# A change to a kernel

A Trainium2 kernel in raw Bass. Each change is traced through the code before it is run; then its result is given, and at the end why.

## The inputs

From the reference program:

~~~python
D_MODEL = 1024
BATCH = 1
SEQ = 512
DEPTH = 2
DEC_BATCH = 1
DEC_SEQ = 64
PAST_LEN = 128
CHUNK = 64
N_MIXERS = 2
N_POOL_LAYERS = (DEPTH + 1) // N_MIXERS
N_MLSTM_LAYERS = DEPTH // N_MIXERS
POOL_WINDOWS = (2, 4, 8, 16)
POOL_GROUPS = len(POOL_WINDOWS)
POOL_GROUP_WIDTH = D_MODEL // POOL_GROUPS
POOL_HIST = max(POOL_WINDOWS) - 1
MLSTM_HEADS = 4
MLSTM_DQK = D_MODEL // (2 * MLSTM_HEADS)
MLSTM_DV = D_MODEL // MLSTM_HEADS
MLSTM_QK = MLSTM_HEADS * MLSTM_DQK
MLSTM_V = MLSTM_HEADS * MLSTM_DV
MLSTM_IN = 2 * MLSTM_QK + 2 * MLSTM_V + 2 * MLSTM_HEADS
D_FF = 2816
EPS = 1e-6
kernel_name = 'pool_mlstm_macaron_stream_step'
_drawn_inputs = setup_inputs
def setup_inputs(seed: int = 0) -> dict:
    key = jax.random.key(seed)
    ks = jax.random.split(key, 24)
    f32 = jnp.float32
    def nrm(k, shape, scale):
        return jax.random.normal(k, shape, f32) * scale
    b_f = jnp.broadcast_to(jnp.linspace(3.0, 6.0, MLSTM_HEADS, dtype=f32), (N_MLSTM_LAYERS, MLSTM_HEADS))
    return {
        'x_prompt': nrm(ks[0], (BATCH, SEQ, D_MODEL), 1.0),
        'x_sample': nrm(ks[1], (DEC_BATCH, DEC_SEQ, D_MODEL), 1.0),
        'state_pool': nrm(ks[2], (N_POOL_LAYERS, DEC_BATCH, POOL_HIST, D_MODEL), 1.0),
        'state_mlstm_C': nrm(ks[3], (N_MLSTM_LAYERS, DEC_BATCH, MLSTM_HEADS, MLSTM_DV, MLSTM_DQK), 0.1),
        'state_mlstm_n': nrm(ks[4], (N_MLSTM_LAYERS, DEC_BATCH, MLSTM_HEADS, MLSTM_DQK), 0.1),
        'state_mlstm_m': nrm(ks[5], (N_MLSTM_LAYERS, DEC_BATCH, MLSTM_HEADS), 0.5),
        'norm_ffn1': 1.0 + nrm(ks[6], (DEPTH, D_MODEL), 0.05),
        'ffn1_w_in': nrm(ks[7], (DEPTH, D_MODEL, 2 * D_FF), D_MODEL ** -0.5),
        'ffn1_w_out': nrm(ks[8], (DEPTH, D_FF, D_MODEL), D_FF ** -0.5),
        'norm_mix': 1.0 + nrm(ks[9], (DEPTH, D_MODEL), 0.05),
        'pool_w': nrm(ks[10], (N_POOL_LAYERS, POOL_GROUPS, POOL_GROUP_WIDTH, POOL_GROUP_WIDTH), POOL_GROUP_WIDTH ** -0.5),
        'pool_b': nrm(ks[11], (N_POOL_LAYERS, D_MODEL), 0.02),
        'pool_scale': 1.0 + nrm(ks[12], (N_POOL_LAYERS, D_MODEL), 0.1),
        'mlstm_w_in': nrm(ks[13], (N_MLSTM_LAYERS, D_MODEL, MLSTM_IN), D_MODEL ** -0.5),
        'mlstm_b_i': nrm(ks[14], (N_MLSTM_LAYERS, MLSTM_HEADS), 0.1),
        'mlstm_b_f': b_f + nrm(ks[15], (N_MLSTM_LAYERS, MLSTM_HEADS), 0.1),
        'mlstm_norm': 1.0 + nrm(ks[16], (N_MLSTM_LAYERS, MLSTM_V), 0.05),
        'mlstm_w_out': nrm(ks[17], (N_MLSTM_LAYERS, MLSTM_V, D_MODEL), MLSTM_V ** -0.5),
        'norm_ffn2': 1.0 + nrm(ks[18], (DEPTH, D_MODEL), 0.05),
        'ffn2_w_in': nrm(ks[19], (DEPTH, D_MODEL, 2 * D_FF), D_MODEL ** -0.5),
        'ffn2_w_out': nrm(ks[20], (DEPTH, D_FF, D_MODEL), D_FF ** -0.5),
        'norm_final': 1.0 + nrm(ks[21], (D_MODEL,), 0.05),
    }
def setup_inputs(seed=0):
    import zlib
    import numpy as np
    out = dict(_drawn_inputs(seed))
    spreads = {}
    factors = {'state_mlstm_n': 8.0, 'state_mlstm_m': 8.0, 'mlstm_norm': 3.12}
    for name, (base, spread) in spreads.items():
        noise = np.random.default_rng([zlib.crc32(name.encode()), seed]).standard_normal(out[name].shape)
        drawn = base * np.exp(spread * noise) if base else spread * noise
        out[name] = __import__('jax').numpy.asarray(drawn.astype(out[name].dtype))
    for name, factor in factors.items():
        out[name] = (out[name] * factor).astype(out[name].dtype)
    return out
~~~

## The kernel

This version passes the check below. Parts that the changes do not touch are left out, as marked.

~~~python
import concourse.bass as bass
from concourse import mybir
P = 128
D_MODEL = 1024
DT = D_MODEL // P
SEQ, DEC_SEQ = 512, 64
TOK = SEQ + DEC_SEQ
HALF = TOK // 2
D_FF = 2816
# ... lines 10 to 17 stand in the diff
NB = SEQ // CH + 1
EPS = 1e-6
RING, RAW = 4, 2
U_IN, U_OUT = 2 * FT, 3 * DT
FFN_UNITS = U_IN + U_OUT
U_A = 0
U_POOL = U_A + FFN_UNITS
U_B = U_POOL + GROUPS
U_C = U_B + FFN_UNITS
U_M = U_C + FFN_UNITS
N_PROJ = 3 * DT
U_MOUT = U_M + 1 + N_PROJ
U_D = U_MOUT + DT
# ... lines 31 to 39 left out
def encoder_step(nc, a):
# ... lines 41 to 43 left out
    def sb(name, shape, dt=F32, at=None):
        size = 4
        for s in shape[1:]:
            size *= s
        offset = place[0] if at is None else at
        if at is None:
# ... lines 50 to 56 stand in the diff
    w_raw = sb("w_raw", [P, RAW, 8 * P])
    w_hi, w_lo = sb("w_hi", [P, RING, 8 * P], F32R), sb("w_lo", [P, RING, 8 * P], F32R)
    rstd = sb("rstd", [P, TOK])
    rows_at = place[0]
    tmp = sb("tmp", [P, 2, TOK])
    sumsq, sq = sb("sumsq", [P, TOK]), sb("sq", [P, TOK])
    gains = sb("gains", [P, 7, DT])
    vecs = sb("vecs", [P, 3, DT])
    pool_bs = sb("pool_bs", [P, DT])
    mean_w = sb("mean_w", [P, P])
# ... lines 67 to 74 stand in the diff
    mend = sb("mend", [P, 6, HEADS])
    w_write = sb("w_write", [P, NB, HEADS])
    carry = sb("carry", [P, 4, HEADS])
# ... lines 78 to 81 left out
    def over(name, shape):
        size = 4
        for s in shape[1:]:
            size *= s
        offset = cursor[0]
# ... lines 87 to 95 stand in the diff
    k_t = over("k_t", [P, HEADS, TOK])
    v_one = over("v_one", [P, NB, HEADS, DV + 1])
    k_w = over("k_w", [P, NB, HEADS, P])
    og = over("og", [P, DT, TOK])
    m_b = over("m_b", [P, HEADS, TOK])
# ... lines 101 to 108 stand in the diff
    def pair(b):
        return ps[:, b:b + 2, 0:HALF]
    def halves(ap):
        return ap.rearrange("p (h n) -> p h n", h=2)
    def f32(ap):
        return ap.bitcast(F32)
    sem = nc.alloc_semaphore
    raw_landed = [sem(f"raw_landed{s}") for s in range(RAW)]
    hi_split, lo_split, unit_used = sem("hi_split"), sem("lo_split"), sem("unit_used")
    x_landed = [sem(f"x_landed{j}") for j in range(DT)]
    gains_landed, consts_landed = sem("gains_landed"), sem("consts_landed")
    mean_made, consts_made = sem("mean_made"), sem("consts_made")
    x_ready = sem("x_ready")
    u_hi_ready, u_ready = sem("u_hi_ready"), sem("u_ready")
    sq_step, sumsq_ready = sem("sq_step"), sem("sumsq_ready")
    sq_last = sem("sq_last")
    norm_psum, norm_root, rstd_ready = sem("norm_psum"), sem("norm_root"), sem("rstd_ready")
# ... lines 126 to 128 left out
    class Ffn:
        def __init__(self, name, base, norm, u_base, w_in, w_out):
            self.base, self.norm, self.u_base, self.w_in, self.w_out = base, norm, u_base, w_in, w_out
            self.gate_scaled = sem(name + "_gate_scaled")
            self.silu_done = sem(name + "_silu_done")
            self.mul_done = sem(name + "_mul_done")
            self.psum_read = sem(name + "_psum_read")
# ... lines 136 to 149 stand in the diff
    proj_read = sem("proj_read")
    gate_abs, gate_exp, gate_log = sem("gate_abs"), sem("gate_exp"), sem("gate_log")
    rows_ready, enm_row = sem("rows_ready"), sem("enm_row")
    core_psum, dve_took, act_took = sem("core_psum"), sem("dve_took"), sem("act_took")
    ends_ready, factors_ready = sem("ends_ready"), sem("factors_ready")
# ... lines 155 to 159 left out
    var_ready, root_done, scale_ready, h_scaled = (
        sem("var_ready"), sem("root_done"), sem("scale_ready"), sem("h_scaled"))
    og_ready, u_free = sem("og_ready"), sem("u_free")
    y_psum, y_read, y_hi, y_lo = sem("y_psum"), sem("y_read"), sem("y_hi"), sem("y_lo")
    out_tile, out_pool = sem("out_tile"), sem("out_pool")
# ... lines 165 to 170 stand in the diff
               [("vt", 4), ("vt", 5), ("sk", 3)], [("vt", 6), ("sk", 4)], [("vt", 7)]]
    ITEM_AT = [sum(map(len, AFTER_V[:t])) for t in range(10)]
# ... lines 173 to 179 left out
    ROUNDS = [(0, 2, CH), (2, 4, CH), (4, 5, DEC_SEQ)]
# ... lines 181 to 184 left out
    with block as block:
        @block.sync
        def _(sp):
            def load(n, src, i=0, step=0):
                if n >= RAW:
                    sp.wait_ge(lo_split, n - RAW + 1 + step * i)
                sp.dma_start(w_raw[:, n % RAW, 0:src.shape[1]], src).then_inc(raw_landed[n % RAW], 16)
# ... lines 192 to 197 stand in the diff
                        slot = (f.base + s) % RAW
                        sp.dma_start(w_raw[:, slot, :], f.w_in[2 * i + s, :, :]) \
                            .then_inc(raw_landed[slot], 16)
                with sp.Fori(0, DT // 2) as i:
                    for jj in range(2):
                        k = 0
                        for s, size in enumerate(OUT_UNIT):
                            n = f.base + U_IN + 3 * jj + s
                            sp.wait_ge(lo_split, n - RAW + 1 + 6 * i)
                            sp.dma_start(w_raw[:, n % RAW, 0:size * P],
                                         f.w_out[2 * i + jj, :, k * P:(k + size) * P]) \
# ... lines 209 to 214 stand in the diff
            load_ffn(ffn_c)
            load(U_M, a["mlstm_gates"])
# ... lines 217 to 229 left out
            for j in (2, 3, 0, 4, 5, 1, 6, 7):
# ... lines 231 to 234 left out
                sp.dma_start(a["y"][:, j, :], x[:, j, :]).then_inc(stores, 16)
            sp.wait_ge(stores, 16 * DT)
        @block.gpsimd
        def _(pool):
            pool.memset(mean_w[:, :], 1.0 / D_MODEL).then_inc(mean_made, 1)
# ... lines 240 to 259 stand in the diff
                    pool.tensor_tensor(sumsq[:, :], x[:, j, :], x[:, j, :], ALU.mult).then_inc(sq_step, 1)
                    steps[0] += 1
# ... lines 262 to 272 left out
            def squares_after(norm, tiles=DT):
                pool.wait_ge(norm_psum, norm)
                for j in range(tiles):
                    pool.wait_ge(x_ready, DT * norm + j + 1)
                    square(j, tiles - 1)
# ... lines 278 to 319 stand in the diff
                pool.wait_ge(scale_ready, c // 2 + 1)
                pool.tensor_tensor(v_one[0:n, c, :, 0:DV], v_one[0:n, c, :, 0:DV],
# ... lines 322 to 325 left out
            for j in range(N_POOL_OUT):
                pool.wait_ge(rstd_copied, 1)
# ... lines 328 to 337 stand in the diff
                size = unit_blocks(n) * P
                if n >= U_END:
# ... lines 340 to 343 left out
                if n == U_M:
                    src = w_raw[:, n % RAW, 0:64].rearrange("p (k g c) -> p k g c", k=8, g=2)
                    dst = w_hi[:, n % RING, :].rearrange("p (k g c) -> p k g c", k=8, g=4)
                    act.activation(dst[:, :, 0:2, 0:4], src, ACT.Copy).then_inc(hi_split, 1)
                else:
# ... lines 349 to 355 stand in the diff
                act.activation(halves(rstd[:, :]), pair(6), ACT.Sqrt, bias=eps_col[:, :]) \
                    .then_inc(norm_root, 1)
            def last_square(norm):
                act.activation(warm[:, :], eps_col[:, :], ACT.Sqrt)
                act.wait_ge(sumsq_ready, norm + 1)
                act.wait_ge(x_ready, DT * (norm + 1))
                act.activation(sq[:, :], x[:, DT - 1, :], ACT.Square).then_inc(sq_last, 1)
            def root_cols(norm, n):
                act.wait_ge(norm_psum, norm + 1)
                act.activation(rms_col[:, 0:n], ps[:, 5, 0:n], ACT.Sqrt, bias=eps_col[:, :])
                act.activation(rms_col[0:DEC_SEQ, SAMPLE_COL:SAMPLE_COL + 1],
                               ps[0:DEC_SEQ, 5, SAMPLE_COL:SAMPLE_COL + 1], ACT.Sqrt,
                               bias=eps_col[0:DEC_SEQ, :]).then_inc(norm_root, 1)
# ... lines 369 to 400 left out
            act.wait_ge(gains_landed, 16)
            for j in range(DT):
                act.wait_ge(x_landed[j], 16)
# ... lines 404 to 443 stand in the diff
            ffn(ffn_c, 4)
            root(N_MIX)
# ... lines 446 to 492 left out
            for j in range(DT):
# ... lines 494 to 496 left out
                elif middle:
                    c = middle[1]
                    _, L = block_cols(c)
# ... lines 500 to 508 left out
                if j - 1 in BEFORE_ROOT:
# ... lines 510 to 512 left out
                    act.activation(hv[0:L, first:end, :], hv[0:L, first:end, :], ACT.Sqrt,
                                   scale=1.0 / DV, bias=eps_col[0:L, :]).then_inc(root_done, 1)
# ... lines 515 to 517 left out
            act.wait_ge(state_ready, NB)
            act.dma_start(a["c_prompt"], c_st[:, 2, :, :]).then_inc(c_out_done, 16)
# ... lines 520 to 526 stand in the diff
                if j < DT - 1:
                    act.wait_ge(u_free, j + 1)
                act.wait_ge(x_ready, 5 * DT + j + 1)
# ... lines 530 to 540 left out
        def _(dve):
            order = [0]
            def link(ins):
                order[0] += 1
                ins.then_inc(dve_order, 1)
                dve.wait_ge(dve_order, order[0])
            def lo(n, i=0):
# ... lines 548 to 551 left out
                if n == U_M:
                    src = w_raw[:, n % RAW, 0:64].rearrange("p (k g c) -> p k g c", k=8, g=2)
                    parts = [w[:, n % RING, :].rearrange("p (k g c) -> p k g c", k=8, g=4)[:, :, 0:2, 0:4]
                             for w in (w_hi, w_lo)]
                    dve.tensor_tensor(parts[1], src, f32(parts[0]), ALU.subtract).then_inc(lo_split, 1)
                else:
                    dve.tensor_tensor(w_lo[:, n % RING, 0:size], w_raw[:, n % RAW, 0:size],
# ... lines 559 to 566 stand in the diff
                dve.wait_ge(rstd_ready, norm + 1)
# ... lines 568 to 575 stand in the diff
                rstd_of(f.norm)
                def tile(t, i, ahead):
                    used = f.base + 2 * t + RING * i
                    dve.wait_ge(unit_used, used + 1)
# ... lines 580 to 609 left out
            dve.wait_ge(gains_landed, 16)
            for j in range(DT):
                dve.wait_ge(x_landed[j], 16)
# ... lines 613 to 670 stand in the diff
                .then_inc(proj_read, 1)
            last = dve.tensor_tensor(halves(r_a[:, :]), ps[0:4, 4:6, 0:HALF], halves(rstd[0:4, :]), ALU.mult)
            last.then_inc(proj_read, 1)
# ... lines 674 to 700 left out
            def item(kind, n, k):
# ... lines 702 to 706 left out
                elif kind == "mb" and n == HEADS - 1:
# ... lines 708 to 713 left out
                    dve.tensor_tensor(w_write[0:DEC_SEQ, 4, :], cols[0:DEC_SEQ, 36:40], mend[0:DEC_SEQ, 5, :],
                                      ALU.subtract)
                    dve.tensor_tensor(carry[:, 0:3, :], mend[:, 0:3, :], mend[:, 1:4, :], ALU.subtract)
# ... lines 717 to 722 stand in the diff
                        last = dve.scalar_tensor_tensor(probs[0:L, h, c0:c0 + L], m_b[0:L, h, c0:c0 + L],
                                                        cols[0:L, a0 + h:a0 + h + 1], later[0:L, 0:L],
                                                        ALU.subtract, ALU.max)
                    last.then_inc(expo_ready, 1)
# ... lines 727 to 744 left out
            def chunk(kind, c):
                _, L = block_cols(c)
# ... lines 747 to 782 left out
            for j in range(DT):
# ... lines 784 to 792 left out
                    variance(BEFORE_ROOT.index(j))
                if j - 1 in BEFORE_ROOT:
# ... lines 795 to 801 stand in the diff
                b = 4 + 2 * (j % 2)
                dve.wait_ge(y_psum, j + 1)
# ... lines 804 to 808 left out
                dve.scalar_tensor_tensor(tmp[:, j % 2, SEQ:TOK], ps[:, b + 1, 0:DEC_SEQ], vecs[:, 2, j:j + 1],
                                         og[:, j, SEQ:TOK], ALU.mult, ALU.mult).then_inc(y_read, 1)
                if j >= 1:
                    y_low(j - 1)
            y_low(DT - 1)
# ... lines 814 to 827 stand in the diff
            for c in range(NB):
                _, L = block_cols(c)
# ... lines 830 to 837 left out
        def _(pe):
            def block_mm(n, kk, k, bank, first, last):
                w_h, w_l = (w[:, n % RING, kk * P:(kk + 1) * P] for w in (w_hi, w_lo))
                m_h, m_l = k
                for p, (w, m) in enumerate(((w_h, m_h), (w_h, m_l), (w_l, m_h))):
                    for h in range(2):
                        mm = pe.matmul(ps[:, bank + h, 0:HALF], w, m[:, h * HALF:(h + 1) * HALF],
                                       start=first and p == 0, stop=last and p == 2)
                return mm
            def u_tile(k):
                return u_hi[:, k, :], u_lo[:, k, :]
            def project(n, bank, i=0, ready=None, base=0, middle=None, each=None):
                pe.wait_ge(lo_split, n + 1 + RING * i)
                for k in range(DT):
                    if ready is not None:
                        pe.wait_ge(ready, base + k + 1)
                    mm = block_mm(n, k, u_tile(k), bank, k == 0, k == DT - 1)
                    if k == DT - 1:
                        mm.then_inc(unit_used, 1)
                    elif each is not None:
                        mm.then_inc(each, 1)
                    if k == 3 and middle:
                        middle()
            def norm(n):
                pe.wait_ge(sumsq_ready, n + 1)
                for h in range(2):
                    mm = pe.matmul(ps[:, 6 + h, 0:HALF], mean_w[:, :], sumsq[:, h * HALF:(h + 1) * HALF],
                                   start=True, stop=True)
# ... lines 866 to 872 stand in the diff
                    pe.matmul(ps[0:L, 5, col:col + 1], sumsq[:, c0:c0 + L], mean_w[:, 0:1],
# ... lines 874 to 879 stand in the diff
                    if ahead:
                        ahead(k)
                    pe.wait_ge(ready, base + k + 1)
                    for s in range(2):
                        if k == 0:
                            pe.wait_ge(lo_split, n + s + 1)
                        mm = block_mm(n + s, k, u_tile(k), bank + 2 * s, k == 0, k == DT - 1)
# ... lines 887 to 906 stand in the diff
                        project(f.base + 2 * t, 4 * t, i)
                        project(f.base + 2 * t + 1, 4 * t + 2, i)
                with pe.Fori(0, DT // 4) as i:
                    for jj in range(4):
                        pe.wait_ge(f.psum_read, FT - 1)
                        pe.wait_ge(x_ready, DT * (f.norm + 1) + (4 * i + jj - 1 if jj else 3 * i))
                        k = 0
                        for s, size in enumerate(OUT_UNIT):
                            n = f.base + U_IN + 3 * jj + s
                            pe.wait_ge(lo_split, n + 1 + 3 * 4 * i)
                            for kk in range(size):
                                if jj == 0:
                                    pe.wait_ge(f.h_ready, k + 1)
                                mm = block_mm(n, kk, (h_hi[:, k, :], h_lo[:, k, :]), 2 * (jj % 2),
                                              k == 0, k == FT - 1)
                                k += 1
                            mm.then_inc(unit_used, 1)
            pe.wait_ge(mean_made, 1)
            for _ in range(18):
# ... lines 926 to 946 stand in the diff
                if g > 2:
# ... lines 948 to 1049 left out
            for c in range(NB):
# ... lines 1051 to 1053 left out
                while t < c0 + L:
                    h = t // HALF
                    e = min(c0 + L, (h + 1) * HALF)
                    mm = pe.matmul(ps[:, 6 + h, t - h * HALF:e - h * HALF], mean_w[0:L, :],
                                   diag[0:L, c, t - c0:e - c0], start=True, stop=True)
                    t = e
# ... lines 1060 to 1065 stand in the diff
    import numpy as np
    import concourse.bacc as bacc
# ... lines 1068 to 1076 left out
    gains = np.stack([f1[0], mx[0], f2[0], f1[1], mx[1], f2[1], np.asarray(norm_final)], 1)
    vecs = np.stack([np.asarray(v)[0] for v in (pool_b, pool_scale, mlstm_norm)], 1)
# ... lines 1079 to 1084 stand in the diff
        "gains": _tiles(gains).transpose(0, 2, 1),
        "vecs": _tiles(vecs).transpose(0, 2, 1),
# ... lines 1087 to 1120 left out
~~~

## The check

Each version is built for the chip and then run in the instruction-level simulator with its race detector on. The run must end, and the outputs must be finite and agree with the reference within bounds. A version can fail by a data race, a semaphore race, a deadlock, NaN or inf, wrong values, a read of memory that it has not written, or a refusal by the build. The simulator fills memory that was never written with NaN and refuses most reads of bytes that still belong to an earlier tile. The race detector takes semaphore waits and drains, with what follows from them, as order. Queue order serves between TensorE's matmuls and transposes, except in the row-tile case below; on another engine it does not order a compute instruction's write after an earlier compute instruction's read, whatever the distance. It also counts as data races, when nothing orders them, two engines on one PSUM bank and 32-partition quadrant, reads included; two matmuls from different row tiles of one tiling mode into one bank and quadrant; and two Pool instructions in which different Q7 cores both read or both write the same 16 partitions, the cores being counted from each operand's start partition. A wait on an engine's compute instruction covers its earlier compute instructions. Most reads of SBUF or PSUM bytes last written under another tensor's name are refused, padding included.

## Change 1, to the kernel above

~~~diff
--- before.py
+++ after.py
@@ -10,8 +10,7 @@
 FT = D_FF // P
 HIST = 15
 GROUPS = 4
-EXT = TOK + 2 * HIST
-PROMPT0, SAMPLE0 = HIST, HIST + SEQ + HIST
+IN, NEXT, START, LAST, BAND = 0, 128, 128 + HIST, 128 + 2 * HIST, 128 + 2 * HIST + DEC_SEQ
 HEADS = 4
 DV = 256
 CH = 128
@@ -50,7 +49,7 @@
             place[0] += (size + 31) // 32 * 32
         return nc.alloc_sbuf_tensor_at(name, shape, dt, offset=offset)
     x = sb("x", [P, DT, TOK])
-    u_hi, u_lo = sb("u_hi", [P, DT, TOK], F32R), sb("u_lo", [P, DT, TOK], F32R)
+    u_hi, u_lo = sb("u_hi", [P, DT, TOK + HIST], F32R), sb("u_lo", [P, DT, TOK + HIST], F32R)
     scratch = place[0]
     h_hi, h_lo = sb("h_hi", [P, FT, TOK], F32R), sb("h_lo", [P, FT, TOK], F32R)
     scratch_end = place[0]
@@ -67,8 +66,6 @@
     warm = sb("warm", [P, 1])
     rms_col = sb("rms_col", [P, 40])
     ident = sb("ident", [P, P])
-    later = sb("later", [P, P])
-    corr = sb("corr", [P, GROUPS, 16])
     eps_col, one_col = sb("eps_col", [P, 1]), sb("one_col", [P, 1])
     gate_b, m_first = sb("gate_b", [4, 2]), sb("m_first", [4, 1])
     cols = sb("cols", [P, 44])
@@ -87,9 +84,10 @@
         cursor[0] += (size + 31) // 32 * 32
         assert cursor[0] <= scratch_end, name
         return sb(name, shape, at=offset)
-    ext = over("ext", [P, DT, EXT])
-    win_a, win_p = over("win_a", [P, 2, 2, EXT]), over("win_p", [P, 2, 2, EXT])
+    z = over("z", [P, GROUPS, NB, 2 * P])
     pool_y = over("pool_y", [P, 2, TOK])
+    state = over("state", [P, 2, DT, HIST])
+    bands = sb("bands", [P, GROUPS, BAND], at=rows_at)
     cursor[0] = scratch
     q_t = over("q_t", [P, HEADS, TOK])
     junk = sb("junk", [P, DV], at=cursor[0])
@@ -101,8 +99,11 @@
     probs = over("probs", [P, HEADS, TOK])
     c_st = over("c_st", [P, 3, HEADS, DV + 1])
     sel = over("sel", [4, HEADS, P])
+    later = over("later", [P, P])
     cursor[0] = scratch
     diag = over("diag", [P, NB, P])
+    hist = sb("hist", [P, DT, HIST], at=scratch)
+    assert GROUPS * BAND <= 2 * TOK
     row = [sb(f"row{n}", [4, TOK], at=rows_at + n * TOK * 4) for n in range(4)]
     r_a, r_f, r_e, r_m = row
     ps = nc.alloc_psum_tensor("ps", [P, 8, 512], F32)
@@ -136,14 +137,14 @@
             self.h_hi_ready = sem(name + "_h_hi_ready")
             self.h_ready = sem(name + "_h_ready")
     ffn_a = Ffn("a", U_A, 0, 0, a["ffn1_in"][0], a["ffn1_out"][0])
-    ffn_b = Ffn("b", U_B, 2, 8, a["ffn2_in"][0], a["ffn2_out"][0])
-    ffn_c = Ffn("c", U_C, 3, 16, a["ffn1_in"][1], a["ffn1_out"][1])
-    ffn_d = Ffn("d", U_D, 5, 32, a["ffn2_in"][1], a["ffn2_out"][1])
+    ffn_b = Ffn("b", U_B, 2, 16, a["ffn2_in"][0], a["ffn2_out"][0])
+    ffn_c = Ffn("c", U_C, 3, 24, a["ffn1_in"][1], a["ffn1_out"][1])
+    ffn_d = Ffn("d", U_D, 5, 40, a["ffn2_in"][1], a["ffn2_out"][1])
     N_POOL, N_MIX, N_FINAL = 1, 4, 6
     N_POOL_OUT = 2
-    hist_landed, ext_zero, ext_scaled = sem("hist_landed"), sem("ext_zero"), sem("ext_scaled")
-    pool_win, pool_win_step = sem("pool_win"), sem("pool_win_step")
-    diff_ready, diff_hi, diff_lo = sem("diff_ready"), sem("diff_hi"), sem("diff_lo")
+    hist_hi, hist_lo, bands_landed = sem("hist_hi"), sem("hist_lo"), sem("bands_landed")
+    z_dve, z_act = sem("z_dve"), sem("z_act")
+    state_step, state_made = sem("state_step"), sem("state_made")
     pool_psum, pool_y_ready = sem("pool_psum"), sem("pool_y_ready")
     pool_out_done, m_out_done, c_out_done = sem("pool_out_done"), sem("m_out_done"), sem("c_out_done")
     state_landed, sel_made = sem("state_landed"), sem("sel_made")
@@ -165,6 +166,9 @@
     SAMPLE_COL = 39
     def block_cols(c):
         return c * CH, (CH if c < NB - 1 else DEC_SEQ)
+    def z_place(g, c, rows):
+        bank = 2 if c == NB - 1 else 3 * (g % 2) + c // 2
+        return ps[0:rows, bank, 2 * P * (c % 2):2 * P * (c % 2 + 1)]
     FIRST_UNITS = [0, 4, 6]
     AFTER_V = [[("cols", 0), ("mb", 0)], [("mb", 1), ("mb", 2)], [("mb", 3), ("vt", 0)],
                [("vt", 1), ("sk", 0)], [("vt", 2), ("sk", 1)], [("vt", 3), ("sk", 2)],
@@ -192,6 +196,9 @@
             def load_ffn(f, first=0):
                 for n in range(first):
                     load(f.base + n, f.w_in[n, :, :])
+                if first:
+                    for j in range(2, DT):
+                        sp.dma_start(x[:, j, :], a["x"][:, j, :]).then_inc(x_landed[j], 16)
                 with sp.Fori(first // 2, FT) as i:
                     for s in range(2):
                         sp.wait_ge(lo_split, f.base + s - RAW + 1 + 2 * i)
@@ -209,6 +216,8 @@
                                 .then_inc(raw_landed[n % RAW], 16)
                             k += size
             load_ffn(ffn_a, first=2)
+            sp.wait_ge(ffn_a.h_ready, FT)
+            sp.dma_start(bands[:, :, :], a["bands"]).then_inc(bands_landed, 16)
             for g in range(GROUPS):
                 load(U_POOL + g, a["pool_w"][g, :, :])
             load_ffn(ffn_b)
@@ -240,20 +249,14 @@
             pool.dma_start(vecs[:, :, :], a["vecs"]).then_inc(consts_landed, 16)
             pool.dma_start(gate_b[:, :], a["gate_b"]).then_inc(consts_landed, 16)
             pool.dma_start(m_first[:, :], a["state_m"]).then_inc(consts_landed, 16)
+            pool.dma_start(hist[:, :, :], a["pool_hist"]).then_inc(consts_landed, 16)
             pool.memset(eps_col[:, :], EPS)
             pool.memset(one_col[:, :], 1.0)
             pool.memset(ident[:, :], 0.0)
-            pool.memset(later[:, :], 0.0)
-            for g in range(GROUPS):
-                w = 2 << g
-                for t in range(w - 1):
-                    pool.memset(corr[:, g, t:t + 1], w / (t + 1.0))
             pool.memset(dd[:, :, :], 0.0).then_inc(consts_made, 1)
             pool.wait_ge(consts_made, 1)
             pool.affine_select(out=ident[:, :], in_=ident[:, :], compare_op=ALU.not_equal, fill=1.0,
-                               base=0, pattern=[[-1, P]], channel_multiplier=1)
-            pool.affine_select(out=later[:, :], in_=later[:, :], compare_op=ALU.is_ge, fill=1e30,
-                               base=0, pattern=[[1, P]], channel_multiplier=-1).then_inc(consts_made, 1)
+                               base=0, pattern=[[-1, P]], channel_multiplier=1).then_inc(consts_made, 1)
             steps = [0]
             def square(j, last=DT - 1):
                 if j == 0:
@@ -278,42 +281,32 @@
             for j in range(DT):
                 pool.wait_ge(x_landed[j], 16)
                 square(j)
-            squares_after(1)
-            g = GROUPS - 1
-            pool.wait_ge(norm_psum, 2)
-            pool.memset(ext[:, :, 0:HIST], 0.0).then_inc(ext_zero, 1)
-            pool.dma_start(ext[:, :, PROMPT0 + SEQ:SAMPLE0], a["pool_hist"]).then_inc(hist_landed, 16)
-            pool.wait_ge(ext_scaled, 1)
+            squares_after(1, DT - 1)
             pool.wait_ge(rstd_ready, N_POOL + 1)
-            for j in (2 * g, 2 * g + 1):
-                pool.tensor_tensor(ext[:, j, PROMPT0:PROMPT0 + SEQ], ext[:, j, PROMPT0:PROMPT0 + SEQ],
-                                   rstd[:, 0:SEQ], ALU.mult).then_inc(pool_win_step, 1)
-                pool.tensor_tensor(ext[:, j, SAMPLE0:EXT], ext[:, j, SAMPLE0:EXT],
-                                   rstd[:, SEQ:TOK], ALU.mult).then_inc(pool_win_step, 1)
-            pool.wait_ge(ext_zero, 1)
-            pool.wait_ge(hist_landed, 16)
-            pool.wait_ge(pool_win_step, 4)
-            src, width = ext[:, 2 * g:2 * g + 2, :], 1
-            for s in range(g + 1):
-                dst = win_p[:, s % 2, :, :]
-                lo = 2 * width - 1
-                add = pool.tensor_tensor(dst[:, :, lo:EXT], src[:, :, lo:EXT],
-                                         src[:, :, lo - width:EXT - width], ALU.add)
-                if s < g:
-                    add.then_inc(pool_win_step, 1)
-                    pool.wait_ge(pool_win_step, 5 + s)
-                else:
-                    add.then_inc(pool_win, 1)
-                src, width = dst, 2 * width
+            for s, end in enumerate((SEQ, TOK)):
+                pool.tensor_tensor(state[:, s, :, :], x[:, :, end - HIST:end],
+                                   rms_col[:, 4 + HIST * s:4 + HIST * (s + 1)].unsqueeze(1)
+                                   .to_broadcast([P, DT, HIST]), ALU.mult).then_inc(state_step, 1)
+            pool.wait_ge(state_step, 2)
+            for s in range(2):
+                last = pool.tensor_tensor(state[:, s, :, :], state[:, s, :, :],
+                                          gains[:, N_POOL, :].unsqueeze(2).to_broadcast([P, DT, HIST]), ALU.mult)
+            last.then_inc(state_made, 1)
+            pool.wait_ge(state_made, 1)
+            for s, name in enumerate(("pool_prompt", "pool_sample")):
+                pool.dma_start(a[name], state[:, s, :, :]).then_inc(pool_out_done, 16)
             squares_after(2)
             squares_after(3)
             squares_after(4)
             pool.wait_ge(norm_psum, N_MIX + 1)
+            pool.memset(later[:, :], 0.0)
             pool.memset(sel[:, :, :], 0.0).then_inc(sel_made, 1)
             pool.wait_ge(sel_made, 1)
             pool.affine_select(out=sel[:, :, :], in_=sel[:, :, :], compare_op=ALU.not_equal, fill=1.0,
                                base=0, pattern=[[-1, HEADS], [0, P]], channel_multiplier=1) \
                 .then_inc(sel_made, 1)
+            pool.affine_select(out=later[:, :], in_=later[:, :], compare_op=ALU.is_ge, fill=1e30,
+                               base=0, pattern=[[1, P]], channel_multiplier=-1)
             pool.memset(v_one[:, :, :, DV:DV + 1], 1.0).then_inc(sel_made, 1)
             for c in range(NB):
                 _, n = block_cols(c)
@@ -328,10 +321,9 @@
                 pool.tensor_tensor(x[:, j, :], tmp[:, j, :], rstd[:, :], ALU.mult).then_inc(out_pool, 1)
         @block.scalar
         def _(act):
-            for j in range(DT):
-                act.dma_start(x[:, j, :], a["x"][:, j, :]).then_inc(x_landed[j], 16)
-                if j == 0:
-                    act.dma_start(gains[:, :, :], a["gains"]).then_inc(gains_landed, 16)
+            act.dma_start(x[:, 0, :], a["x"][:, 0, :]).then_inc(x_landed[0], 16)
+            act.dma_start(gains[:, :, :], a["gains"]).then_inc(gains_landed, 16)
+            act.dma_start(x[:, 1, :], a["x"][:, 1, :]).then_inc(x_landed[1], 16)
             act.wait_ge(mean_made, 1)
             act.activation(warm[:, :], mean_w[:, 0:1], ACT.Copy)
             def hi(n, i=0):
@@ -349,7 +341,7 @@
                     act.activation(w_hi[:, n % RING, 0:size], w_raw[:, n % RAW, 0:size], ACT.Copy) \
                         .then_inc(hi_split, 1)
             def u_high(j, norm):
-                act.activation(u_hi[:, j, :], x[:, j, :], ACT.Copy, scale=gains[:, norm, j:j + 1]) \
+                act.activation(u_hi[:, j, 0:TOK], x[:, j, :], ACT.Copy, scale=gains[:, norm, j:j + 1]) \
                     .then_inc(u_hi_ready, 1)
             def root(norm):
                 act.wait_ge(norm_psum, norm + 1)
@@ -404,40 +396,44 @@
                 u_high(j, 0)
                 if j in FIRST_UNITS:
                     hi(FIRST_UNITS.index(j) + 1)
+            act.wait_ge(consts_landed, 64)
+            act.activation(u_hi[:, :, TOK:TOK + HIST], hist[:, :, :], ACT.Copy).then_inc(hist_hi, 1)
             act.wait_ge(consts_made, 2)
-            ffn(ffn_a, None)
-            root(N_POOL)
-            act.wait_ge(x_ready, 2 * DT)
-            for j in (DT - 2, DT - 1):
-                act.activation(ext[:, j, PROMPT0:PROMPT0 + SEQ], x[:, j, 0:SEQ], ACT.Copy,
-                               scale=gains[:, N_POOL, j:j + 1])
-                last = act.activation(ext[:, j, SAMPLE0:EXT], x[:, j, SEQ:TOK], ACT.Copy,
-                                      scale=gains[:, N_POOL, j:j + 1])
-            last.then_inc(ext_scaled, 1)
+            ffn(ffn_a, N_POOL)
+            last_square(N_POOL)
+            root_cols(N_POOL, 4 + 2 * HIST)
             def pool_out(g):
                 for m in range(2):
                     j = 2 * g + m
                     if m == 0:
-                        act.wait_ge(pool_psum, g + 1)
+                        act.wait_ge(pool_psum, 2 * g + 1)
                     else:
-                        act.wait_ge(unit_used, U_POOL + g + 1)
+                        act.wait_ge(pool_psum, 2 * g + 2)
                     if j >= 2:
                         act.wait_ge(x_ready, 2 * DT + j - 1)
-                    act.activation(halves(pool_y[:, m, :]), pair(2 * (j % 2)), ACT.Identity,
+                    act.activation(pool_y[:, m, 0:SEQ], ps[:, 6 + m, :], ACT.Identity,
+                                   scale=vecs[:, 1, j:j + 1], bias=pool_bs[:, j:j + 1])
+                    act.activation(pool_y[:, m, SEQ:TOK], ps[:, 5, 0:DEC_SEQ], ACT.Identity,
                                    scale=vecs[:, 1, j:j + 1], bias=pool_bs[:, j:j + 1]) \
                         .then_inc(pool_y_ready, 1)
                 for m in range(2):
                     act.wait_ge(x_ready, 2 * DT + 2 * g + m + 1)
                     u_high(2 * g + m, 2)
                 hi(U_B + g)
+            act.wait_ge(rstd_ready, N_POOL + 1)
             for g in range(GROUPS):
-                act.wait_ge(diff_ready, g + 1)
-                act.activation(u_hi[:, 2 * g:2 * g + 2, :], tmp[:, :, :], ACT.Copy).then_inc(diff_hi, 1)
-                if g >= 1:
-                    pool_out(g - 1)
-            act.dma_start(a["pool_prompt"], ext[:, :, PROMPT0 + SEQ - HIST:PROMPT0 + SEQ]) \
-                .then_inc(pool_out_done, 16)
-            act.dma_start(a["pool_sample"], ext[:, :, EXT - HIST:EXT]).then_inc(pool_out_done, 16)
+                act.wait_ge(unit_used, U_POOL + g + 1)
+                act.activation(z[0:DEC_SEQ, g, 4, :], z_place(g, 4, DEC_SEQ), ACT.Copy,
+                               scale=rms_col[0:DEC_SEQ, SAMPLE_COL:SAMPLE_COL + 1])
+                act.activation(z[DEC_SEQ:DEC_SEQ + HIST, g, 4, :],
+                               z_place(g, 4, DEC_SEQ + HIST)[DEC_SEQ:DEC_SEQ + HIST, :], ACT.Copy)
+                for c in (2, 3):
+                    last = act.activation(z[:, g, c, :], z_place(g, c, P), ACT.Copy,
+                                          scale=rms_col[:, c:c + 1])
+                last.then_inc(z_act, 1)
+                if g >= 2:
+                    pool_out(g - 2)
+            pool_out(GROUPS - 2)
             pool_out(GROUPS - 1)
             act.wait_ge(pool_out_done, 32)
             ffn(ffn_b, 3)
@@ -520,7 +516,7 @@
             act.dma_start(a["c_sample"], c_st[:, 0, :, :]).then_inc(c_out_done, 16)
             for j in range(DT):
                 act.wait_ge(y_read, j + 1)
-                act.activation(u_hi[:, j, :], tmp[:, j % 2, :], ACT.Copy).then_inc(y_hi, 1)
+                act.activation(u_hi[:, j, 0:TOK], tmp[:, j % 2, :], ACT.Copy).then_inc(y_hi, 1)
             for j in range(DT - 1):
                 hi(U_MOUT + RING + j)
             for j in range(DT):
@@ -559,8 +555,8 @@
                                       f32(w_hi[:, n % RING, 0:size]), ALU.subtract).then_inc(lo_split, 1)
             def u_low(j, norm, count):
                 dve.wait_ge(u_hi_ready, count)
-                dve.scalar_tensor_tensor(u_lo[:, j, :], x[:, j, :], gains[:, norm, j:j + 1],
-                                         f32(u_hi[:, j, :]), ALU.mult, ALU.subtract).then_inc(u_ready, 1)
+                dve.scalar_tensor_tensor(u_lo[:, j, 0:TOK], x[:, j, :], gains[:, norm, j:j + 1],
+                                         f32(u_hi[:, j, 0:TOK]), ALU.mult, ALU.subtract).then_inc(u_ready, 1)
             def rstd_of(norm):
                 dve.wait_ge(norm_root, norm + 1)
                 dve.reciprocal(rstd[:, :], rstd[:, :]).then_inc(rstd_ready, 1)
@@ -568,8 +564,9 @@
             def rstd_cols(norm, n):
                 dve.wait_ge(norm_root, norm + 1)
                 dve.reciprocal(rms_col[:, 0:n], rms_col[:, 0:n])
-                link(dve.reciprocal(rms_col[0:DEC_SEQ, SAMPLE_COL:SAMPLE_COL + 1],
-                                    rms_col[0:DEC_SEQ, SAMPLE_COL:SAMPLE_COL + 1]))
+                dve.reciprocal(rms_col[0:DEC_SEQ, SAMPLE_COL:SAMPLE_COL + 1],
+                               rms_col[0:DEC_SEQ, SAMPLE_COL:SAMPLE_COL + 1]).then_inc(rstd_ready, 1)
+                dve.wait_ge(rstd_ready, norm + 1)
             def scaled(dst, bank):
                 return dve.tensor_tensor(halves(dst), pair(bank), halves(rstd[:, :]), ALU.mult)
             def ffn(f, next_norm, next_u):
@@ -613,58 +610,36 @@
                 u_low(j, 0, j + 1)
                 if j in FIRST_UNITS:
                     lo(FIRST_UNITS.index(j) + 1)
-            dve.wait_ge(consts_landed, 48)
+            dve.wait_ge(consts_landed, 64)
+            dve.wait_ge(hist_hi, 1)
+            dve.tensor_tensor(u_lo[:, :, TOK:TOK + HIST], hist[:, :, :], f32(u_hi[:, :, TOK:TOK + HIST]),
+                              ALU.subtract).then_inc(hist_lo, 1)
             dve.tensor_tensor(pool_bs[:, :], vecs[:, 0, :], vecs[:, 1, :], ALU.mult) \
                 .then_inc(x_ready, DT)
-            ffn(ffn_a, None, 0)
-            rstd_of(N_POOL)
-            dve.wait_ge(consts_made, 2)
+            ffn(ffn_a, N_POOL, 8)
+            rstd_cols(N_POOL, 4 + 2 * HIST)
             def pool_x(g):
                 for m in range(2):
                     j = 2 * g + m
                     dve.wait_ge(pool_y_ready, j + 1)
+                    if j == 0:
+                        dve.wait_ge(state_made, 1)
                     dve.tensor_tensor(x[:, j, :], x[:, j, :], pool_y[:, m, :], ALU.add).then_inc(x_ready, 1)
                 for m in range(2):
-                    u_low(2 * g + m, 2, DT + 2 * g + m + 1)
+                    u_low(2 * g + m, 2, 2 * DT + 2 * g + m + 1)
                 lo(U_B + g)
             for g in range(GROUPS):
-                w = 2 << g
-                if g < GROUPS - 1:
-                    for j in (2 * g, 2 * g + 1):
-                        dve.scalar_tensor_tensor(ext[:, j, PROMPT0:PROMPT0 + SEQ], x[:, j, 0:SEQ],
-                                                 gains[:, N_POOL, j:j + 1], rstd[:, 0:SEQ], ALU.mult, ALU.mult)
-                        last = dve.scalar_tensor_tensor(ext[:, j, SAMPLE0:EXT], x[:, j, SEQ:TOK],
-                                                        gains[:, N_POOL, j:j + 1], rstd[:, SEQ:TOK],
-                                                        ALU.mult, ALU.mult)
-                    link(last)
-                    if g == 0:
-                        dve.wait_ge(ext_zero, 1)
-                        dve.wait_ge(hist_landed, 16)
-                    src, width = ext[:, 2 * g:2 * g + 2, :], 1
-                    for s in range(g + 1):
-                        dst = win_a[:, s % 2, :, :]
-                        first = 2 * width - 1
-                        link(dve.tensor_tensor(dst[:, :, first:EXT], src[:, :, first:EXT],
-                                               src[:, :, first - width:EXT - width], ALU.add))
-                        src, width = dst, 2 * width
-                else:
-                    dve.wait_ge(pool_win, 1)
-                    src = win_p[:, g % 2, :, :]
-                head = src[:, :, PROMPT0:PROMPT0 + w - 1]
-                link(dve.tensor_tensor(head, head,
-                                       corr[:, g, 0:w - 1].unsqueeze(1).to_broadcast([P, 2, w - 1]), ALU.mult))
-                for t0, e0, n in ((0, PROMPT0, SEQ), (SEQ, SAMPLE0, DEC_SEQ)):
-                    last = dve.scalar_tensor_tensor(tmp[:, :, t0:t0 + n], src[:, :, e0:e0 + n], 1.0 / w,
-                                                    ext[:, 2 * g:2 * g + 2, e0:e0 + n], ALU.mult, ALU.subtract)
-                last.then_inc(diff_ready, 1)
-                dve.wait_ge(diff_hi, g + 1)
-                dve.tensor_tensor(u_lo[:, 2 * g:2 * g + 2, :], tmp[:, :, :], f32(u_hi[:, 2 * g:2 * g + 2, :]),
-                                  ALU.subtract).then_inc(diff_lo, 1)
-                if g >= 1:
-                    pool_x(g - 1)
+                dve.wait_ge(unit_used, U_POOL + g + 1)
+                for c in range(2):
+                    last = dve.tensor_scalar(z[:, g, c, :], z_place(g, c, P), rms_col[:, c:c + 1], None,
+                                             ALU.mult)
+                last.then_inc(z_dve, 1)
+                if g >= 2:
+                    pool_x(g - 2)
+            pool_x(GROUPS - 2)
             pool_x(GROUPS - 1)
-            ffn(ffn_b, 3, 16)
-            ffn(ffn_c, 4, 24)
+            ffn(ffn_b, 3, 24)
+            ffn(ffn_c, 4, 32)
             rstd_of(N_MIX)
             dve.wait_ge(unit_used, U_M + 1)
             dve.tensor_tensor(halves(r_f[:, :]), ps[32:36, 4:6, 0:HALF], halves(rstd[32:36, :]), ALU.mult) \
@@ -717,6 +692,8 @@
                     dve.tensor_tensor(carry[:, 3, :], mend[:, 4, :], mend[:, 5, :], ALU.subtract) \
                         .then_inc(ends_ready, 1)
                 elif kind == "sk":
+                    if n == 0:
+                        dve.wait_ge(sel_made, 3)
                     c0, L = block_cols(n)
                     a0 = 4 * n if n < NB - 1 else 36
                     for h in range(HEADS):
@@ -795,7 +772,7 @@
                     head_scale(BEFORE_ROOT.index(j - 1))
             def y_low(j):
                 dve.wait_ge(y_hi, j + 1)
-                dve.tensor_tensor(u_lo[:, j, :], tmp[:, j % 2, :], f32(u_hi[:, j, :]), ALU.subtract) \
+                dve.tensor_tensor(u_lo[:, j, 0:TOK], tmp[:, j % 2, :], f32(u_hi[:, j, 0:TOK]), ALU.subtract) \
                     .then_inc(y_lo, 1)
             dve.wait_ge(m_out_done, 32)
             for j in range(DT):
@@ -814,14 +791,14 @@
             for j in range(DT):
                 if j == DT - 1:
                     for jj in range(DT - 2):
-                        u_low(jj, 5, 4 * DT + jj + 1)
+                        u_low(jj, 5, 5 * DT + jj + 1)
                 dve.wait_ge(unit_used, U_MOUT + j + 1)
                 dve.tensor_tensor(halves(x[:, j, :]), halves(x[:, j, :]), pair(2 * (j % 2)), ALU.add) \
                     .then_inc(x_ready, 1)
                 if j < DT - 1:
                     lo(U_MOUT + RING + j)
             for j in (DT - 2, DT - 1):
-                u_low(j, 5, 4 * DT + j + 1)
+                u_low(j, 5, 5 * DT + j + 1)
             lo(U_MOUT + RING + DT - 1)
             ffn(ffn_d, None, 0)
             rstd_cols(N_FINAL, 4)
@@ -866,7 +843,7 @@
                 mm.then_inc(norm_psum, 1)
             def norm_cols(n):
                 pe.wait_ge(sumsq_ready, n + 1)
-                pe.wait_ge(sq_last, {N_POOL: 1, N_FINAL: 1}[n])
+                pe.wait_ge(sq_last, {N_POOL: 1, N_FINAL: 2}[n])
                 for c in range(NB):
                     c0, L = block_cols(c)
                     col = c if c < NB - 1 else SAMPLE_COL
@@ -874,6 +851,11 @@
                               start=True, stop=False)
                     mm = pe.matmul(ps[0:L, 5, col:col + 1], sq[:, c0:c0 + L], mean_w[:, 0:1],
                                    start=False, stop=True)
+                if n == N_POOL:
+                    for s, end in enumerate((SEQ, TOK)):
+                        at = ps[:, 5, 4 + HIST * s:4 + HIST * (s + 1)]
+                        pe.matmul(at, mean_w[:, :], sumsq[:, end - HIST:end], start=True, stop=False)
+                        mm = pe.matmul(at, mean_w[:, :], sq[:, end - HIST:end], start=False, stop=True)
                 mm.then_inc(norm_psum, 1)
             def project_two(n, bank, ready, base, ahead=None):
                 for k in range(DT):
@@ -887,20 +869,23 @@
                         if k == DT - 1:
                             mm.then_inc(unit_used, 1)
             def ffn(f):
-                for t in range(2):
-                    if t == 0 and f.norm == 0:
-                        project_two(f.base, 0, u_ready, 0)
-                        norm(0)
-                        continue
-                    if t == 0:
-                        pe.wait_ge(x_ready, DT * (f.norm + 1) - 1)
-                    project(f.base + 2 * t, 4 * t, ready=u_ready if t == 0 else None, base=f.u_base)
-                    if t == 0:
-                        norm(f.norm)
-                        pe.wait_ge(x_ready, DT * (f.norm + 1))
-                    else:
-                        pe.wait_ge(norm_root, f.norm + 1)
-                    project(f.base + 2 * t + 1, 4 * t + 2)
+                if f is ffn_a:
+                    project_two(f.base, 0, u_ready, f.u_base)
+                    project(f.base + 2, 4)
+                    norm(f.norm)
+                elif f is ffn_b:
+                    project_two(f.base, 0, u_ready, f.u_base)
+                    norm(f.norm)
+                    project(f.base + 2, 4)
+                else:
+                    pe.wait_ge(x_ready, DT * (f.norm + 1) - 1)
+                    project(f.base, 0, ready=u_ready, base=f.u_base)
+                    norm(f.norm)
+                    pe.wait_ge(x_ready, DT * (f.norm + 1))
+                    project(f.base + 1, 2)
+                    project(f.base + 2, 4)
+                pe.wait_ge(norm_root, f.norm + 1)
+                project(f.base + 3, 6)
                 with pe.Fori(1, FT // 2) as i:
                     for t in range(2):
                         pe.wait_ge(f.psum_read, 2 * i + t - 1)
@@ -926,21 +911,59 @@
                 pe.matmul(ps[:, 7, 0:P], mean_w[:, :], mean_w[:, :], start=True, stop=True)
             pe.wait_ge(consts_made, 2)
             ffn(ffn_a)
-            pe.wait_ge(x_ready, 2 * DT)
-            norm(N_POOL)
-            for g in range(GROUPS):
+            def pool_project(g):
                 pe.wait_ge(lo_split, U_POOL + g + 1)
-                pe.wait_ge(diff_lo, g + 1)
+                pe.wait_ge(u_ready, DT + 2 * g + 2)
+                w_h, w_l = (w[:, (U_POOL + g) % RING, :] for w in (w_hi, w_lo))
+                if g >= 2:
+                    pe.wait_ge(z_dve, g - 1)
+                    pe.wait_ge(z_act, g - 1)
+                for c in range(NB):
+                    if g == 0 and c == NB - 1:
+                        pe.wait_ge(x_ready, 2 * DT)
+                    elif c == NB - 1:
+                        pe.wait_ge(z_act, g)
+                    c0, L = block_cols(c)
+                    if c == NB - 1:
+                        L += HIST
+                    for k in range(2):
+                        u_h, u_l = (u[:, 2 * g + k, c0:c0 + L] for u in (u_hi, u_lo))
+                        for p, (u, w) in enumerate(((u_h, w_h), (u_h, w_l), (u_l, w_h))):
+                            mm = pe.matmul(z_place(g, c, L), u, w[:, 2 * P * k:2 * P * (k + 1)],
+                                           start=k == 0 and p == 0, stop=k == 1 and p == 2)
+                mm.then_inc(unit_used, 1)
+            def pool_windows(g):
+                pe.wait_ge(z_dve, g + 1)
+                pe.wait_ge(z_act, g + 1)
                 for m in range(2):
                     j = 2 * g + m
-                    if j >= 2:
-                        pe.wait_ge(pool_y_ready, j - 1)
-                    for k in range(2):
-                        mm = block_mm(U_POOL + g, 2 * k + m, u_tile(2 * g + k), 2 * (j % 2), k == 0, k == 1)
-                    mm.then_inc((pool_psum, unit_used)[m], 1)
+                    zs = [z[:, g, c, m * P:(m + 1) * P] for c in range(NB - 1)]
+                    pe.matmul(ps[:, 6 + m, 0:HIST], zs[0], bands[:, g, START:LAST], start=True, stop=True)
+                    pe.matmul(ps[:, 6 + m, HIST:CH], zs[0], bands[:, g, IN + HIST:NEXT], start=True, stop=True)
+                    for c in range(1, NB - 1):
+                        pe.matmul(ps[:, 6 + m, c * CH:(c + 1) * CH], zs[c], bands[:, g, IN:NEXT],
+                                  start=True, stop=False)
+                        pe.matmul(ps[:, 6 + m, c * CH:c * CH + HIST], zs[c - 1], bands[:, g, NEXT:START],
+                                  start=False, stop=True)
+                    rows = DEC_SEQ + HIST
+                    if j:
+                        pe.wait_ge(pool_y_ready, j)
+                    pe.matmul(ps[:, 5, 0:DEC_SEQ], z[0:rows, g, NB - 1, m * P:(m + 1) * P],
+                              bands[0:rows, g, LAST:BAND], start=True, stop=True).then_inc(pool_psum, 1)
+            pe.wait_ge(x_ready, 2 * DT - 1)
+            pe.wait_ge(hist_lo, 1)
+            pool_project(0)
+            norm_cols(N_POOL)
+            pool_project(1)
+            pool_project(2)
+            pe.wait_ge(bands_landed, 16)
+            pool_windows(0)
+            pool_project(3)
+            for g in range(1, GROUPS):
+                pool_windows(g)
             ffn(ffn_b)
             ffn(ffn_c)
-            project(U_M, 4, ready=u_ready, base=3 * DT)
+            project(U_M, 4, ready=u_ready, base=4 * DT)
             norm(N_MIX)
             pe.wait_ge(x_ready, 5 * DT)
             for g in range(1, 9):
@@ -1060,6 +1083,20 @@
             mm.then_inc(spread, 1)
 def _tiles(v):
     return v.reshape((DT, P) + v.shape[1:]).swapaxes(0, 1)
+def _bands():
+    import numpy as np
+    bands = np.zeros((P, GROUPS, BAND), np.float32)
+    for g in range(GROUPS):
+        w = 2 << g
+        s, t = np.arange(P)[:, None], np.arange(P)[None, :]
+        inside = (s <= t) & (s > t - w)
+        bands[:, g, IN:NEXT] = inside / w - (s == t)
+        bands[:, g, NEXT:START] = (s > P + t[:, :HIST] - w) / w
+        bands[:, g, START:LAST] = (inside / np.minimum(t + 1, w) - (s == t))[:, :HIST]
+        bands[:DEC_SEQ, g, LAST:BAND] = bands[:DEC_SEQ, g, IN:IN + DEC_SEQ]
+        past = np.arange(-HIST, 0)[:, None]
+        bands[DEC_SEQ:DEC_SEQ + HIST, g, LAST:BAND] = (past > t[:, :DEC_SEQ] - w) / w
+    return bands
 def kernel(x_prompt, x_sample, state_pool, state_mlstm_C, state_mlstm_n, state_mlstm_m, norm_ffn1,
            ffn1_w_in, ffn1_w_out, norm_mix, pool_w, pool_b, pool_scale, mlstm_w_in, mlstm_b_i, mlstm_b_f,
            mlstm_norm, mlstm_w_out, norm_ffn2, ffn2_w_in, ffn2_w_out, norm_final):
@@ -1079,6 +1116,7 @@
     ins = {
         "x": _tiles(np.concatenate([np.asarray(x_prompt)[0], np.asarray(x_sample)[0]]).T),
         "pool_hist": _tiles(np.asarray(state_pool)[0, 0].T),
+        "bands": _bands(),
         "state_c": np.concatenate([np.asarray(state_mlstm_C)[0, 0].transpose(2, 0, 1),
                                    np.asarray(state_mlstm_n)[0, 0].T[:, :, None]], 2),
         "state_m": np.asarray(state_mlstm_m)[0, 0].reshape(HEADS, 1),
~~~

### Trace

1. Hunks in order.
 - Constants: IN=0, NEXT=128, START=143, LAST=158, BAND=222.
 - `u_hi`/`u_lo` widened by 15 columns. `later` and `corr` leave fixed SBUF. New `z`, `state`, `bands`, `hist`; `later` moves to the overlay.
 - `u_base` values, new semaphores and `z_place` (banks 0-4).
 - SP: x tiles 2-7, and a `bands` load.
 - Pool: `hist` load, `state` computation, `later` built late.
 - Act: hist split, `last_square`/`root_cols` for N_POOL, `pool_out` from banks 6, 7, 5, z copies.
 - DVE: `rstd_cols` increments `rstd_ready`, z copies, new counts, a `sel_made` wait.
 - PE: history columns in `norm_cols`, a reordered `ffn`, `pool_project`, `pool_windows`.
 - Host: `_bands`.

2. Overlay space.
 - In bytes: q_t, k_t, m_b and probs 4x9216=36864; v_one 20576 padded; k_w 10240; og 18432; c_st 12352; sel 2048. That is 100512, and `later` brings it to 101024. The scratch is 2x22x576x4=101376, so the assert holds by 352.
 - `bands` is 4x222x4=3552, under the 4608 of tmp.
 - Fixed SBUF grows by 960 and loses 768, net +192. The visible tensors sum to about 212256 against about 212,800 usable. Some small allocations are left out, so the total cannot be formed.

3. `hist` lies at scratch, under h_hi.
 - Its DMA is the fourth on `consts_landed`, and both readers wait for 64, the full sum.
 - Could act overwrite it in ffn_a before DVE reads it? The visible order puts the hist subtraction ahead of DVE's ffn_a work, and h comes from DVE's product. The act lines of `ffn` are left out; `psum_read` names that order. Act's own read is covered too, since DVE waits `hist_hi`.

4. `bands` over tmp.
 - SP waits `ffn_a.h_ready` at FT=22, so every h tile is split before the write. PE waits `bands_landed` at 16.
 - The next tmp writer is ffn_b, whose DVE tile first waits `unit_used` at a ffn_b unit, which follows the windows in PE order. No conflict is printed.

5. Counts.
 - u sets: norm 0 is 1-8, pool 9-16, norm 2 17-24, norm 3 25-32, norm 4 33-40, norm 5 41-48. The bases 0, 16, 24, 40, `base=4 * DT`, next_u values 8, 24, 32, and the 2DT and 5DT `u_low` counts agree.
 - `rstd_ready`: 1, then 2 at N_POOL through `rstd_cols`, 3 to 6, and 7 at the end. DVE's `norm + 1` fits.
 - `sq_last`: 1, then 2.

6. `norm_cols(N_POOL)`.
 - It waits `sumsq_ready` 2, given by seven squared tiles, and `sq_last` 1, tile 7.
 - Bank 5 gets columns 0-3, 39 (64 rows), 4-18 and 19-33. Each start/stop pair closes before the next start, so clearing the bank's bits loses nothing (the Trainium skill, PSUM page).
 - `root_cols` reads 0:34, all written on all partitions. Was bank 5 free? ffn_a's output matmuls waited `h_ready` 22, so the tile 21 read was over.

7. `pool_project`.
 - g=0 writes bank 0 (c=0,1), bank 1 (c=2,3), bank 2 (c=4). The last ffn_a tiles read banks 0-1 (j=6) and 2-3 (j=7). `x_ready` 15 covers the first and 16, waited before c=4, the second.
 - g=1 uses banks 3, 4 and 2; bank 2 waits `z_act` 1. g=2 returns to 0 and 1 after `z_dve` 1 and `z_act` 1. g=3 waits `z_dve` 2 and `z_act` 3.
 - DVE reads only bank 0 or 3, act only 1 or 4 and 2, so the two never share one.
 - Weight columns 256k match the former blocks 2k+m. Sample tokens are 512:591, and 576:591 is the hist split guarded by `hist_lo`.

8. z.
 - 20480 bytes at scratch over old h_hi; writers wait `unit_used` U_POOL+g+1, after ffn_a's matmuls.
 - Rows 64-78 start at partition 64 and are copied unscaled, since the history is already normalized; the others take rms_col.
 - DVE's PSUM source has an SBUF pointer scalar, and act may read PSUM: both legal.

9. `pool_windows`.
 - Bank 6 for g=1 is written before the wait `pool_y_ready` 2. Is it still being read? At j=1 PE waited for 1, which marks act's bank 6 and 5 reads of j=0 done. Bank 7 at j=3 follows the wait for 2 at j=2. Bank 5 waits j each time. The suspicion fails by one step of lag that matches the bank order.
 - 0:15 and 15:128 are separate starts; later chunks add the first 15 columns with start=False on bits just set.

10. Deadlock.
 - PE: project 0, norm, 1, 2, windows 0, project 3, windows 1-3. Act: z 0, 1, 2, `pool_out(0)`, z 3, `pool_out(1)`, then 2 and 3.
 - `pool_out(0)` needs windows 0, which needs z 0 and bands. Its x_ready 17 and 18 come from `pool_x(0)` after DVE's z 2. z 3 needs project 3, which needs z 2. No cycle. Each `hi(U_B+g)` follows the use of its ring slot.

11. `state`.
 - Pool reads x and rms_col after `rstd_ready` 2. DVE's first x add waits `state_made` 1.
 - The in-place product waits `state_step` 2, the DMA waits `state_made`, and act waits `pool_out_done` 32 before ffn_b writes h_hi. State ends at byte 26048, inside h_hi.
 - Column 4+15s+t is the mean over partitions, the same on each, for the right token.

12. PE `ffn`.
 - ffn_b writes banks 0-3 after windows 3 waited z counts of 4. norm(2) writes 6 and 7 after `sumsq_ready` 3, which needs `x_ready` 24, hence `pool_y_ready` 8. That covers bank 5 for unit 2 as well.
 - For ffn_c and ffn_d unit 2 now precedes the `norm_root` wait, but it uses banks 4 and 5, which root does not read. Unit 3 still waits.

13. `later`. Pool waits `norm_psum` 5, after PE's last h_lo read. Its memset is covered by `sel_made` 1. DVE's first `sk` waits 3, posted by the v_one memset after the select.

14. Bands arithmetic.
 - Window sum over w minus identity; the first 15 prompt columns divide by min(t+1, w), as `corr` did; the sample adds past rows with s > t-w. By linearity, applying W first leaves the result the same. Shapes (128,128), (128,15), (64,64) and (15,64) fit.

15. Nothing found breaks. The riskiest new access is the rewriting of banks 5-7 in `pool_windows`, closed by `pe.wait_ge(pool_y_ready, j)`. What remains open is the left-out part of the SBUF total and the left-out `ffn` bodies. A pass is expected.

Verdict before the run: it passes the check (chance of passing: 80 in 100).

### Result

The version passed the check.

## Why change 1 passed

A near version failed with a data race:

~~~text
PsumBankConflict: PSUM bank conflict (core 0): Activation READ(ps) and the earlier PE WRITE(ps) both use PSUM bank 2, partitions 0-31, and nothing orders them: the earlier instruction is PE instruction #3261 and engine Activation is only synchronized with PE instructions through #3232.
Prior Instruction I-4261 :  PE Matmult out=[dt.float32@ps_set+1280:[[4096, 79], [1, 256]]] in=[dt.float32r@w_lo_56_set+1280:[[4096, 128], [1, 256]], dt.float32r@u_hi_50_set+2285:[[4728, 128], [1, 79]]] start_tensor_calc=False stop_tensor_calc=False tile_size=(128, 128) tile_position=(0, 0) 
[cut]
~~~

From that version to this one (the hunks that bear on the fault; 4 others are left out):

~~~diff
--- before.py
+++ after.py
@@ -168,6 +168,6 @@
         return c * CH, (CH if c < NB - 1 else DEC_SEQ)
     def z_place(g, c, rows):
-        at = 2 * P * ((6, 7, 8, 9, 5)[c] if g % 2 else c)
-        return ps[0:rows, at // 512, at % 512:at % 512 + 2 * P]
+        bank = 2 if c == NB - 1 else 3 * (g % 2) + c // 2
+        return ps[0:rows, bank, 2 * P * (c % 2):2 * P * (c % 2 + 1)]
     FIRST_UNITS = [0, 4, 6]
     AFTER_V = [[("cols", 0), ("mb", 0)], [("mb", 1), ("mb", 2)], [("mb", 3), ("vt", 0)],
@@ -424,11 +424,12 @@
             for g in range(GROUPS):
                 act.wait_ge(unit_used, U_POOL + g + 1)
-                for c in (2, 3):
-                    act.activation(z[:, g, c, :], z_place(g, c, P), ACT.Copy, scale=rms_col[:, c:c + 1])
                 act.activation(z[0:DEC_SEQ, g, 4, :], z_place(g, 4, DEC_SEQ), ACT.Copy,
                                scale=rms_col[0:DEC_SEQ, SAMPLE_COL:SAMPLE_COL + 1])
                 act.activation(z[DEC_SEQ:DEC_SEQ + HIST, g, 4, :],
-                               z_place(g, 4, DEC_SEQ + HIST)[DEC_SEQ:DEC_SEQ + HIST, :], ACT.Copy) \
-                    .then_inc(z_act, 1)
+                               z_place(g, 4, DEC_SEQ + HIST)[DEC_SEQ:DEC_SEQ + HIST, :], ACT.Copy)
+                for c in (2, 3):
+                    last = act.activation(z[:, g, c, :], z_place(g, c, P), ACT.Copy,
+                                          scale=rms_col[:, c:c + 1])
+                last.then_inc(z_act, 1)
                 if g >= 2:
                     pool_out(g - 2)
@@ -921,4 +922,6 @@
                     if g == 0 and c == NB - 1:
                         pe.wait_ge(x_ready, 2 * DT)
+                    elif c == NB - 1:
+                        pe.wait_ge(z_act, g)
                     c0, L = block_cols(c)
                     if c == NB - 1:
~~~

The weakest place is PSUM bank 2. `z_place` puts the sample block `c == NB - 1` of every group there, so group g+1 writes the bank from which Activation copies group g.

In the near version group 0's sample block sat at element 1024 and group 1's at 1280. Those are different columns of the same bank. The message shows PE writing 79 rows by 256 columns at 1280, with `u_hi` at 2285 = 3*591+512 (tile 3, group 1), against an Activation read of bank 2. The message does not name the instruction that reads; it is likely the copy of `z_place(0, 4, ...)`.

Group 1 had no wait on `z_act`, because that wait stood only under `g >= 2`. Disjoint columns do not help: the check's rule and the Trainium skill's PSUM page both count bank and quadrant.

The passing version adds `elif c == NB - 1: pe.wait_ge(z_act, g)`. At g=1 PE waits for 1, which is posted after group 0's bank 2 copies; at g=3 it waits for 3. At g=0, `x_ready` 16 covers ffn_a's last reads of the bank.

Moving the sample copies ahead of `c in (2, 3)` keeps them under the single `z_act` increment on the last copy. The new bank formula leaves the sharing in place, so the wait is what orders it.

On a chip. No chip run of this version is shown, and a pass in the simulator leaves that open.

The trace in hindsight. The forecast was right. Step 7 decided it: "bank 2 waits `z_act` 1" for g=1 and "`z_act` 3" for g=3 are among the waits that the near version lacked.

Step 12 is false where it says "unit 2 now precedes the `norm_root` wait". The old loop at t=1 also ran `project(f.base + 2, 4)` before that wait, so the order is unchanged.

Step 15 named banks 5-7 as the riskiest access, though the near version's message lies in bank 2, which step 7 had closed.

Step 2's total and the `ffn` bodies behind steps 3 and 4 rested on left-out lines. The pass settles that the build found space and that no race was reported there.

To carry over. When successive groups place a block in one shared PSUM bank, check that each group's write waits for the previous group's read, even at disjoint columns, and start with the first groups, which a guard such as `g >= 2` skips.
